# A change to a kernel

A Trainium2 kernel in Tile. Each change is traced through the code before it is run; then its result is given, and at the end why.

## The inputs

From the reference program:

~~~python
D_MODEL = 1024
BATCH = 1
SEQ = 256
DEPTH = 1
DEC_BATCH = 1
DEC_SEQ = 1024
PAST_LEN = 256
GRID_W = 64
N_HEADS = 8
N_KV_HEADS = 2
HEAD_DIM = 64
GROUP = N_HEADS // N_KV_HEADS
ATTN_W = N_HEADS * HEAD_DIM
KV_W = N_KV_HEADS * HEAD_DIM
WINDOW = 128
ATTN_SCALE = HEAD_DIM ** -0.5
ROPE_BASE = 10000.0
ROPE_PAIRS_AXIS = HEAD_DIM // 4
D_RNN = 512
N_RNN_BLOCKS = 8
RNN_BLOCK = D_RNN // N_RNN_BLOCKS
CONV_W = 4
CONV_LEFT = 2
RG_C = 8.0
D_MIX = ATTN_W + D_RNN
D_IN = ATTN_W + 2 * KV_W + 2 * D_RNN
N_MOD = 6
PEER_HEADS = 8
N_KEYS = 128
N_EXPERTS = N_KEYS * N_KEYS
PEER_DQ = 256
PEER_TOPK = 16
PEER_BLOCK = 128
EPS = 1e-6
kernel_name = "hymba_rglru_swa_peer_diffusion_step"
_drawn_inputs = setup_inputs
def setup_inputs(seed: int = 0) -> dict:
    key = jax.random.key(seed)
    ks = jax.random.split(key, 32)
    f32 = jnp.float32
    nrm = lambda k, shape, s: jax.random.normal(k, shape, f32) * s
    a0 = jax.random.uniform(ks[13], (DEPTH, 2, D_RNN), f32, 0.9, 0.999)
    sig = a0 ** (1.0 / RG_C)
    rg_lambda = jnp.log(sig) - jnp.log1p(-sig)
    return {
        "x_prompt": nrm(ks[0], (BATCH, SEQ, D_MODEL), 1.0),
        "x_sample": nrm(ks[1], (DEC_BATCH, DEC_SEQ, D_MODEL), 1.0),
        "cache_k": nrm(ks[2], (DEC_BATCH, DEPTH, PAST_LEN, N_KV_HEADS, HEAD_DIM), 1.0),
        "cache_v": nrm(ks[3], (DEC_BATCH, DEPTH, PAST_LEN, N_KV_HEADS, HEAD_DIM), 1.0),
        "state_rnn": nrm(ks[4], (DEC_BATCH, DEPTH, 2, D_RNN), 0.5),
        "c": nrm(ks[5], (DEC_BATCH, D_MODEL), 1.0),
        "c_ctx": nrm(ks[6], (D_MODEL,), 1.0),
        "w_mod": nrm(ks[7], (DEPTH, D_MODEL, N_MOD * D_MODEL), 0.5 * D_MODEL ** -0.5),
        "b_mod": nrm(ks[8], (DEPTH, N_MOD * D_MODEL), 0.02),
        "g_norm_mix": 1.0 + nrm(ks[9], (DEPTH, D_MODEL), 0.1),
        "g_norm_ffn": 1.0 + nrm(ks[10], (DEPTH, D_MODEL), 0.1),
        "w_in": nrm(ks[11], (DEPTH, D_MODEL, D_IN), D_MODEL ** -0.5),
        "conv_w": nrm(ks[12], (DEPTH, CONV_W, D_RNN), CONV_W ** -0.5),
        "conv_b": nrm(ks[14], (DEPTH, D_RNN), 0.02),
        "rg_w_a": nrm(ks[15], (DEPTH, 2, N_RNN_BLOCKS, RNN_BLOCK, RNN_BLOCK), RNN_BLOCK ** -0.5),
        "rg_b_a": nrm(ks[16], (DEPTH, 2, D_RNN), 0.02),
        "rg_w_i": nrm(ks[17], (DEPTH, 2, N_RNN_BLOCKS, RNN_BLOCK, RNN_BLOCK), RNN_BLOCK ** -0.5),
        "rg_b_i": nrm(ks[18], (DEPTH, 2, D_RNN), 0.02),
        "rg_lambda": rg_lambda,
        "attn_sink": nrm(ks[19], (DEPTH, N_HEADS), 0.5),
        "w_out": nrm(ks[20], (DEPTH, D_MIX, D_MODEL), D_MIX ** -0.5),
        "peer_w_query": nrm(ks[21], (DEPTH, D_MODEL, PEER_HEADS, PEER_DQ), D_MODEL ** -0.5),
        "peer_sub_keys": nrm(ks[22], (DEPTH, PEER_HEADS, 2, N_KEYS, PEER_DQ // 2), (PEER_DQ // 2) ** -0.5),
        "peer_u": nrm(ks[23], (DEPTH, N_EXPERTS, D_MODEL), D_MODEL ** -0.5),
        "peer_v": nrm(ks[24], (DEPTH, N_EXPERTS, D_MODEL), PEER_HEADS ** -0.5),
        "g_final": 1.0 + nrm(ks[25], (D_MODEL,), 0.1),
    }
def setup_inputs(seed=0):
    import zlib
    import numpy as np
    out = dict(_drawn_inputs(seed))
    spreads = {}
    factors = {'cache_k': 5.086,
     'cache_v': 4.367,
     'g_norm_ffn': 3.041,
     'rg_b_a': 8.0,
     'rg_b_i': 7.58,
     'attn_sink': 35.495}
    for name, (base, spread) in spreads.items():
        noise = np.random.default_rng([zlib.crc32(name.encode()), seed]).standard_normal(out[name].shape)
        drawn = base * np.exp(spread * noise) if base else spread * noise
        out[name] = __import__('jax').numpy.asarray(drawn.astype(out[name].dtype))
    for name, factor in factors.items():
        out[name] = (out[name] * factor).astype(out[name].dtype)
    return out
~~~

## The kernel

This version passes the check below.

~~~python
from contextlib import ExitStack
import numpy as np
import concourse.bass as bass
import concourse.tile as tile
from concourse import mybir
from concourse._compat import with_exitstack
F32 = mybir.dt.float32
F32R = mybir.dt.float32r
F16 = mybir.dt.float16
BF16 = mybir.dt.bfloat16
I32 = mybir.dt.int32
U32 = mybir.dt.uint32
AF = mybir.ActivationFunctionType
OP = mybir.AluOpType
AX = mybir.AxisListType
PSUM = bass.MemoryType.PSUM
DRAM = bass.MemoryType.DRAM
P = 128
D = 1024
KD = D // P
S_CTX = 256
S_LAT = 1024
N_CTX = S_CTX // P
N_LAT = S_LAT // P
NT = N_CTX + N_LAT
NH = 8
HD = 64
GRID_W = 64
NEXP = 16384
EPS = 1e-6
BIG = 3.0e38
MASKED = -1.0e30
SCALE = HD ** -0.5
SEGS = [(0, 1, 16), (1, 1, 8), (2, 1, 5), (3, 1, 4), (4, 1, 3), (5, 3, 2), (8, 8, 1)]
NC = sum(n * b for _, n, b in SEGS)
CSTEP = 32768.0
N_DENSE = 0
N_GATHER = N_LAT - N_DENSE
TD = N_DENSE * P
@with_exitstack
def body(ctx: ExitStack, tc: tile.TileContext, i, o):
    nc = tc.nc
    V, A, T, G = nc.vector, nc.scalar, nc.tensor, nc.gpsimd
    def pool(es, name, bufs=1, **kw):
        return es.enter_context(tc.tile_pool(name=name, bufs=bufs, reuse_waits="tile", **kw))
    const = pool(ctx, "const", side="right")
    keep = pool(ctx, "keep", side="right")
    dram = pool(ctx, "dram", space=DRAM)
    def load(name, shape, p=const, dt=F32):
        t = p.tile(shape, dt, name=name)
        nc.sync.dma_start(t, i[name])
        return t
    ident = load("ident", [P, P])
    cvec = load("cvec", [P, KD, 2])
    gmix = load("gmix", [P, KD])
    chan = load("chan", [P, 4, 15])
    sink = load("sink", [P, NH])
    ctab = load("ctab", [P, NC])
    nhalf = const.tile([P, 1], F32, name="nhalf")
    V.memset(nhalf, -0.5)
    nsink = const.tile([P, NH], F32, name="nsink")
    V.tensor_scalar(nsink, sink, -1.0, None, op0=OP.mult)
    x1d = [dram.tile([P, D], F32, name=f"x1d{t}") for t in range(NT)]
    h2d = [dram.tile([P, D], F32, name=f"h2d{t}") for t in range(NT)]
    modd = dram.tile([2, 4 * D], F32, name="modd")
    a1 = const.tile([P, KD, 2], F32, name="a1")
    b1 = const.tile([P, KD, 2], F32, name="b1")
    lru = const.tile([P, 4, 8], F32, name="lru")
    def split(hi, lo, src, eng=None):
        A.activation(hi, src, AF.Copy)
        (eng or V).tensor_tensor(lo, src, hi, op=OP.subtract)
    def mm3(out, lhs, rhs, first, last):
        T.matmul(out, lhs[0], rhs[0], start=first, stop=False)
        T.matmul(out, lhs[0], rhs[1], start=False, stop=False)
        T.matmul(out, lhs[1], rhs[0], start=False, stop=last)
    def rstd_of(ss, p):
        m = p.tile([P, 1], F32, name="rs_m", bufs=3)
        V.tensor_scalar(m, ss, 1.0 / D, EPS, op0=OP.mult, op1=OP.add)
        r = p.tile([P, 1], F32, name="rs_r", bufs=3)
        G.tensor_tensor(r, m, nhalf, op=OP.pow)
        s = p.tile([P, 1], F32, name="rs_s", bufs=3)
        V.tensor_scalar(s, r, r, m, op0=OP.mult, op1=OP.mult)
        V.tensor_scalar(s, s, -0.5, 1.5, op0=OP.mult, op1=OP.add)
        V.tensor_tensor(r, r, s, op=OP.mult)
        return r
    def modulations():
        with ExitStack() as es:
            p1 = pool(es, "mod")
            ps = pool(es, "modp", 2, space=PSUM)
            bmod = load("bmod", [2, 6 * D], p1)
            gffn = load("gffn", [2, D], p1)
            sig = p1.tile([P, KD, 2], F32, name="sig")
            A.activation(sig, cvec, AF.Tanh, scale=0.5)
            V.tensor_scalar(sig, sig, 0.5, 0.5, op0=OP.mult, op1=OP.add)
            V.tensor_tensor(sig, cvec, sig, op=OP.mult)
            modr = p1.tile([2, 6 * D], F32, name="modr")
            for n in range(12):
                w = p1.tile([P, KD, 512], F32, name="w", bufs=4)
                for k in range(0, KD, 4):
                    nc.sync.dma_start(w[:, k:k + 4], i["w_mod"][n, :, k:k + 4])
                p = ps.tile([2, 512], F32, name="p")
                for k in range(KD):
                    T.matmul(p, sig[:, k, :], w[:, k, :], start=(k == 0), stop=(k == KD - 1))
                V.tensor_tensor(modr[:, n * 512:(n + 1) * 512], p, bmod[:, n * 512:(n + 1) * 512], op=OP.add)
                if n == 3:
                    pc = ps.tile([P, 2 * KD, 2], F32, name="pc", bufs=1)
                    for v in range(2 * KD):
                        T.transpose(pc[:, v, :], modr[:, v * P:(v + 1) * P], ident[:2, :2])
                    V.tensor_copy(b1, pc[:, 0:KD])
                    V.tensor_scalar(a1, pc[:, KD:2 * KD], 1.0, None, op0=OP.add)
                    V.tensor_tensor(a1, a1, gmix[:, :, None].to_broadcast([P, KD, 2]), op=OP.mult)
            V.scalar_tensor_tensor(modr[:, 4 * D:5 * D], modr[:, 4 * D:5 * D], 1.0, gffn, op0=OP.add, op1=OP.mult)
            nc.sync.dma_start(modd, modr[:, 2 * D:6 * D])
    def mod_row(t, cond, v):
        nc.sync.dma_start(t, modd[cond:cond + 1, v * D:(v + 1) * D].to_broadcast([P, D]))
        return t
    def lru_constants():
        with ExitStack() as es:
            lt = pool(es, "lt")
            lam = chan[:, :, 9:11]
            z, q, r, acc = (lt.tile([P, 4, 2], F32, name=f"l{n}") for n in range(4))
            V.tensor_scalar(q, lam, -1.0, None, op0=OP.mult)
            V.tensor_tensor(z, lam, q, op=OP.min)
            A.activation(z, z, AF.Exp)
            V.tensor_scalar(r, z, 2.0, None, op0=OP.add)
            V.reciprocal(r, r)
            V.tensor_tensor(z, z, r, op=OP.mult)
            V.tensor_tensor(r, z, z, op=OP.mult)
            V.tensor_scalar(acc, r, 1.0 / 17, 1.0 / 15, op0=OP.mult, op1=OP.add)
            for n in (13, 11, 9, 7, 5, 3, 1):
                V.tensor_tensor(acc, acc, r, op=OP.mult)
                V.tensor_scalar(acc, acc, 1.0 / n, None, op0=OP.add)
            V.tensor_tensor(acc, acc, z, op=OP.mult)
            V.tensor_scalar(q, q, 0.0, None, op0=OP.max)
            V.scalar_tensor_tensor(acc, acc, 2.0, q, op0=OP.mult, op1=OP.add)
            V.tensor_scalar(lru[:, :, 0:2], acc, -4.0, None, op0=OP.mult)
            V.tensor_scalar(lru[:, :, 2:4], acc, 4.0, None, op0=OP.mult)
            V.tensor_scalar(lru[:, :, 4:8], chan[:, :, 5:9], 0.5, None, op0=OP.mult)
    def front(cond):
        lat = cond == 1
        S, n, x_in, pre = ((S_CTX, N_CTX, i["x_prompt"], "c"), (S_LAT, N_LAT, i["x_sample"], "l"))[cond]
        t_0 = N_CTX if lat else 0
        NB = min(512, S)
        with ExitStack() as fs:
            fo = pool(fs, pre + "fo")
            qT = fo.tile([P, 4, S], F32, name="qT")
            gy = fo.tile([P, 4, S], F32, name="gy")
            with ExitStack() as es:
                fi = pool(es, pre + "fi")
                kT = fi.tile([P, S], F32, name="kT")
                vv = fi.tile([P, n, P], F32, name="vv")
                xr = fi.tile([P, 4, S + 3], F32, name="xr")
                project(cond, pre, S, n, x_in, NB, qT, gy, kT, vv, xr)
                if lat:
                    rotate(pre, qT, kT)
                with ExitStack() as e2:
                    lr = pool(e2, pre + "lr")
                    at = pool(e2, pre + "at")
                    ps = pool(e2, pre + "ps", space=PSUM)
                    recur(cond, lr, ps, S, NB, gy, xr)
                    attend(cond, at, ps, S, n, qT, kT, vv)
            finish(cond, pre, S, n, t_0, x_in, qT, gy)
    def project(cond, pre, S, n, x_in, NB, qT, gy, kT, vv, xr):
        lat = cond == 1
        with ExitStack() as es:
            hp = pool(es, pre + "hp")
            ps = pool(es, pre + "pp", 2, space=PSUM)
            hh = hp.tile([P, KD, S], F32R, name="hh")
            hl = hp.tile([P, KD, S], F32R, name="hl")
            for t in range(n):
                ts = slice(t * P, (t + 1) * P)
                x = hp.tile([P, D], F32, name="x", bufs=2)
                nc.sync.dma_start(x, x_in[ts, :])
                f = hp.tile([P, KD, P], F32, name="f", bufs=2)
                ss = hp.tile([P, 1], F32, name="ss", bufs=2)
                A.activation(f.rearrange("p k t -> p (k t)"), x, AF.Square, accum_out=ss)
                rs = rstd_of(ss, hp)
                V.tensor_scalar(x, x, rs, None, op0=OP.mult)
                for kk in range(2):
                    p = ps.tile([P, 4, P], F32, name="tr")
                    for k in range(4):
                        T.transpose(p[:, k, :], x[:, (kk * 4 + k) * P:(kk * 4 + k + 1) * P], ident)
                    for k in range(4):
                        kc = kk * 4 + k
                        A.activation(f[:, kc, :], p[:, k, :], AF.Identity,
                                     scale=a1[:, kc, cond:cond + 1], bias=b1[:, kc, cond:cond + 1])
                split(hh[:, :, ts], hl[:, :, ts], f)
            V.memset(xr[:, :, 0:2], 0.0)
            V.memset(xr[:, :, S + 2:S + 3], 0.0)
            for m in (6, 7, 8, 9, 10, 11, 12, 13, 4, 5, 0, 1, 2, 3):
                w = hp.tile([P, KD, P], F32, name="w", bufs=2)
                nc.sync.dma_start(w, i["w_in"][m])
                wh = hp.tile([P, KD, P], F32R, name="wh", bufs=2)
                wl = hp.tile([P, KD, P], F32R, name="wl", bufs=2)
                split(wh, wl, w)
                for b in range(S // NB):
                    bs = slice(b * NB, (b + 1) * NB)
                    p = ps.tile([P, NB], F32, name="mm", bufs=3)
                    for k in range(KD):
                        mm3(p, (wh[:, k], wl[:, k]), (hh[:, k, bs], hl[:, k, bs]), k == 0, k == KD - 1)
                    if m < 4:
                        A.activation(qT[:, m, bs], p, AF.Copy)
                    elif m == 4:
                        A.activation(kT[:, bs], p, AF.Copy)
                    elif m == 5:
                        vT = hp.tile([P, NB], F32, name="vT", bufs=1)
                        A.activation(vT, p, AF.Copy)
                        pt = ps.tile([P, NB // P, P], F32, name="tr")
                        for t in range(NB // P):
                            T.transpose(pt[:, t, :], vT[:, t * P:(t + 1) * P], ident)
                        V.tensor_copy(vv[:, b * NB // P:(b + 1) * NB // P, :], pt)
                    elif m < 10:
                        A.activation(xr[:, m - 6, 2 + b * NB:2 + (b + 1) * NB], p, AF.Copy)
                    else:
                        A.activation(gy[:, m - 10, bs], p, AF.Gelu_apprx_tanh)
            if not lat:
                pt = ps.tile([P, n, P], F32, name="tr")
                for t in range(n):
                    T.transpose(pt[:, t, :], kT[:, t * P:(t + 1) * P], ident)
                kk = hp.tile([P, n, P], F32, name="kk")
                V.tensor_copy(kk, pt)
                nc.sync.dma_start(o["new_k"].rearrange("(t p) c -> p t c", p=P), kk)
                nc.sync.dma_start(o["new_v"].rearrange("(t p) c -> p t c", p=P), vv)
    def rotate(pre, qT, kT):
        with ExitStack() as es:
            hp = pool(es, pre + "ro")
            ps = pool(es, pre + "rp", 2, space=PSUM)
            cosT = load("cosT", [P, S_LAT], hp)
            sinT = load("sinT", [P, S_LAT], hp)
            swap = load("swap", [P, P], hp)
            for m in (4, 0, 1, 2, 3):
                for b in range(2):
                    bs = slice(b * 512, (b + 1) * 512)
                    src = kT[:, bs] if m == 4 else qT[:, m, bs]
                    p = ps.tile([P, 512], F32, name="mm")
                    T.matmul(p, swap, src, start=True, stop=True)
                    t1 = hp.tile([P, 512], F32, name="t1", bufs=2)
                    V.tensor_tensor(t1, p, sinT[:, bs], op=OP.mult)
                    G.tensor_tensor(src, src, cosT[:, bs], op=OP.mult)
                    V.tensor_tensor(src, src, t1, op=OP.add)
    def recur(cond, st, ps, S, NB, gy, xr):
        lat = cond == 1
        fin = st.tile([P, 4, 2], F32, name="fin")
        for c in range(4):
            xc = st.tile([P, S], F32, name="xc", bufs=2)
            V.tensor_scalar(xc, xr[:, c, 0:S], chan[:, c, 0:1], chan[:, c, 4:5], op0=OP.mult, op1=OP.add)
            for j in range(1, 4):
                V.scalar_tensor_tensor(xc, xr[:, c, j:j + S], chan[:, c, j:j + 1], xc, op0=OP.mult, op1=OP.add)
            hs = []
            for d in range(2):
                wg = st.tile([P, 2, P], F32, name="wg", bufs=2)
                nc.sync.dma_start(wg, i["w_rg"][d, c])
                av = st.tile([P, S], F32, name="av", bufs=2)
                gi = st.tile([P, S], F32, name="gi", bufs=2)
                bv = st.tile([P, S], F32, name=f"bv{d}")
                for b in range(S // NB):
                    bs = slice(b * NB, (b + 1) * NB)
                    for g, dst in ((0, av), (1, gi)):
                        p = ps.tile([P, NB], F32, name="gate", bufs=1)
                        T.matmul(p, wg[:, g, :], xc[:, bs], start=True, stop=True)
                        A.activation(dst[:, bs], p, AF.Tanh, scale=0.5, bias=lru[:, c, 4 + 2 * g + d:5 + 2 * g + d])
                nl = lru[:, c, d:d + 1]
                pl = lru[:, c, 2 + d:3 + d]
                A.activation(bv, av, AF.Tanh, scale=pl, bias=pl)
                A.activation(av, av, AF.Exp, scale=nl, bias=nl)
                tv = st.tile([P, S], F32, name="tv")
                V.tensor_scalar(tv, bv, 2.0, 2.0, op0=OP.mult, op1=OP.add)
                V.reciprocal(tv, tv)
                V.tensor_tensor(bv, bv, tv, op=OP.mult)
                A.activation(bv, bv, AF.Sqrt)
                V.scalar_tensor_tensor(gi, gi, 1.0, xc, op0=OP.add, op1=OP.mult)
                V.tensor_tensor(gi, bv, gi, op=OP.mult)
                init = chan[:, c, 11 + d:12 + d] if lat else 0.0
                if d == 0:
                    V.tensor_tensor_scan(bv, av, gi, init, op0=OP.mult, op1=OP.add)
                else:
                    V.tensor_tensor_scan(bv[:, ::-1], av[:, ::-1], gi[:, ::-1], init, op0=OP.mult, op1=OP.add)
                hs.append(bv)
            if not lat:
                V.tensor_copy(fin[:, c, 0:1], hs[0][:, S - 1:S])
                V.tensor_copy(fin[:, c, 1:2], hs[1][:, 0:1])
            V.tensor_tensor(hs[0], hs[0], hs[1], op=OP.add)
            V.tensor_tensor(gy[:, c, :], hs[0], gy[:, c, :], op=OP.mult)
        if not lat:
            nc.sync.dma_start(o["new_rnn"], fin)
    def attend(cond, st, ps, S, n, qT, kT, vv):
        lat = cond == 1
        base = S_CTX if lat else 0
        if lat:
            kc = load("kcT", [P, S_CTX], st)
            vc = load("vc", [P, 2, P], st)
            maskf = load("maskf", [P, 2, P], st)
            identb = st.tile([P, P], BF16, name="identb")
            V.tensor_copy(identb, ident)
            maskb = st.tile([P, 2, P], BF16, name="maskb")
            V.tensor_copy(maskb, maskf)
        for t in range(n):
            ts = slice(t * P, (t + 1) * P)
            lo, hi = (max(t - 1, 0), min(t + 1, n - 1)) if lat else (0, n - 1)
            W = (hi - lo + 1) * P + base
            H2 = W // 2
            nk = W // P
            for g in range(2):
                gs = slice(g * 64, g * 64 + 64)
                pr = st.tile([P, 4, W], F32, name="pr", bufs=2)
                negm = st.tile([P, 4], F32, name="negm", bufs=2)
                sums = st.tile([P, 4], F32, name="sums", bufs=2)
                den = st.tile([P, 4], F32, name="den", bufs=2)
                for c in range(4):
                    h = g * 4 + c
                    s = ps.tile([P, 2, 512], F32, name="s", bufs=2)
                    qh = qT[gs, c, ts]
                    for bank in range(2):
                        c0, c1 = bank * H2, (bank + 1) * H2
                        mms = []
                        if c0 < base:
                            e = min(c1, base)
                            mms.append((0, e - c0, qh, kc[gs, c0:e]))
                        if c1 > base:
                            b0 = max(c0, base)
                            k0 = lo * P - base
                            mms.append((b0 - c0, H2, qh, kT[gs, k0 + b0:k0 + c1]))
                        if lat:
                            for blk, mi in ((t - 1, 0), (t + 1, 1)):
                                if lo <= blk <= hi:
                                    m0 = base + (blk - lo) * P
                                    b0, e = max(m0, c0), min(m0 + P, c1)
                                    if b0 < e:
                                        mms.append((b0 - c0, e - c0, identb, maskb[:, mi, b0 - m0:e - m0]))
                        for x, (u0, u1, lhs, rhs) in enumerate(mms):
                            T.matmul(s[:, bank, u0:u1], lhs, rhs, start=(x == 0), stop=(x == len(mms) - 1),
                                     skip_group_check=True)
                    V.reduce_max(den[:, c:c + 1], s[:, :, :H2], axis=AX.XY)
                    V.tensor_scalar(negm[:, c:c + 1], den[:, c:c + 1], -SCALE, nsink[:, h:h + 1], op0=OP.mult, op1=OP.min)
                    A.activation(pr[:, c].rearrange("p (b w) -> p b w", b=2), s[:, :, :H2], AF.Exp,
                                 bias=negm[:, c:c + 1], scale=SCALE, accum_out=sums[:, c:c + 1])
                V.tensor_tensor(den, sink[:, g * 4:g * 4 + 4], negm, op=OP.add)
                A.activation(den, den, AF.Exp)
                V.tensor_tensor(den, den, sums, op=OP.add)
                V.reciprocal(den, den)
                for c in range(4):
                    G.tensor_scalar(pr[:, c], pr[:, c], den[:, c:c + 1], None, op0=OP.mult)
                po = ps.tile([P, 4, P], F32, name="po", bufs=1)
                for j in range(nk):
                    pt = ps.tile([P, 4, P], F32, name="pt", bufs=2)
                    for c in range(4):
                        T.transpose(pt[:, c], pr[:, c, j * P:(j + 1) * P], ident)
                    pT = st.tile([P, 4, P], F32, name="pT", bufs=3)
                    A.activation(pT, pt, AF.Copy)
                    if lat and j < 2:
                        vb = vc[:, j, gs]
                    else:
                        vb = vv[:, lo + j - (2 if lat else 0), gs]
                    T.matmul(po[gs], vb, pT, start=(j == 0), stop=(j == nk - 1))
                A.activation(qT[gs, :, ts], po[gs], AF.Copy)
    def finish(cond, pre, S, n, t_0, x_in, qT, gy):
        with ExitStack() as es:
            wp = pool(es, pre + "wo")
            ps = pool(es, pre + "po", 2, space=PSUM)
            ga1, sh2, a2 = (mod_row(wp.tile([P, D], F32, name=f"mod{v}"), cond, v) for v in range(3))
            woh, wol = [], []
            for k in range(KD):
                w = wp.tile([P, D], F32, name="w", bufs=2)
                nc.sync.dma_start(w, i["w_out"][k])
                wh = wp.tile([P, D], F32R, name=f"wh{k}")
                wl = wp.tile([P, D], F32R, name=f"wl{k}")
                split(wh, wl, w)
                woh.append(wh)
                wol.append(wl)
            for t in range(n):
                ts = slice(t * P, (t + 1) * P)
                oh = wp.tile([P, KD, P], F32R, name="oh", bufs=2)
                ol = wp.tile([P, KD, P], F32R, name="ol", bufs=2)
                split(oh[:, 0:4], ol[:, 0:4], qT[:, :, ts])
                split(oh[:, 4:8], ol[:, 4:8], gy[:, :, ts])
                x = wp.tile([P, D], F32, name="x", bufs=2)
                nc.sync.dma_start(x, x_in[ts, :])
                h2 = wp.tile([P, D], F32, name="h2", bufs=2)
                for hf in range(2):
                    cols = slice(hf * 512, (hf + 1) * 512)
                    p = ps.tile([P, 512], F32, name="mm", bufs=3)
                    for k in range(KD):
                        mm3(p, (oh[:, k], ol[:, k]), (woh[k][:, cols], wol[k][:, cols]), k == 0, k == KD - 1)
                    V.tensor_tensor(h2[:, cols], p, ga1[:, cols], op=OP.mult)
                    V.tensor_tensor(x[:, cols], h2[:, cols], x[:, cols], op=OP.add)
                nc.sync.dma_start(x1d[t_0 + t], x)
                ss = wp.tile([P, 1], F32, name="ss", bufs=2)
                A.activation(h2, x, AF.Square, accum_out=ss)
                rs = rstd_of(ss, wp)
                V.scalar_tensor_tensor(h2, x, rs, a2, op0=OP.mult, op1=OP.mult)
                V.tensor_tensor(h2, h2, sh2, op=OP.add)
                nc.sync.dma_start(h2d[t_0 + t], h2)
    def transpose_h2(st, ps, hh, hl, tiles):
        for n, t in enumerate(tiles):
            ts = slice(n * P, (n + 1) * P)
            h2 = st.tile([P, D], F32, name="h2", bufs=2)
            nc.sync.dma_start(h2, h2d[t])
            for kk in range(2):
                p = ps.tile([P, 4, P], F32, name="tr", bufs=2)
                for k in range(4):
                    T.transpose(p[:, k], h2[:, (kk * 4 + k) * P:(kk * 4 + k + 1) * P], ident)
                split(hh[:, kk * 4:kk * 4 + 4, ts], hl[:, kk * 4:kk * 4 + 4, ts], p)
    def retrieve(pre, tiles, sink_of):
        n = len(tiles)
        N = n * P
        nb = -(-N // 512)
        NB = N // nb
        with ExitStack() as es:
            st = pool(es, pre + "r")
            ps = pool(es, pre + "rp", 2, space=PSUM)
            hh = st.tile([P, KD, N], F32R, name="hh")
            hl = st.tile([P, KD, N], F32R, name="hl")
            transpose_h2(st, ps, hh, hl, tiles)
            keys = load("keysT", [P, 16, P], st)
            qs = st.tile([P, 16, N], F32, name="qs")
            for m in range(16):
                w = st.tile([P, KD, P], F32, name="w", bufs=2)
                nc.sync.dma_start(w, i["w_query"][m])
                wh = st.tile([P, KD, P], F32R, name="wh", bufs=2)
                wl = st.tile([P, KD, P], F32R, name="wl", bufs=2)
                split(wh, wl, w)
                for b in range(nb):
                    bs = slice(b * NB, (b + 1) * NB)
                    p = ps.tile([P, NB], F32, name="mm")
                    for k in range(KD):
                        mm3(p, (wh[:, k], wl[:, k]), (hh[:, k, bs], hl[:, k, bs]), k == 0, k == KD - 1)
                    A.activation(qs[:, m, bs], p, AF.Copy)
            for x, t in enumerate(tiles):
                vals = st.tile([P, 16, 16], F32, name="vals", bufs=2)
                idxs = st.tile([P, 16, 16], U32, name="idxs", bufs=2)
                for qd in range(4):
                    s = ps.tile([P, 4, P], F32, name="sc", bufs=3)
                    for j in range(4):
                        T.matmul(s[:, j], qs[:, qd * 4 + j, x * P:(x + 1) * P], keys[:, qd * 4 + j], start=True, stop=True)
                    for j in range(4):
                        v, ix = vals[:, qd * 4 + j], idxs[:, qd * 4 + j]
                        V.max(v[:, 0:8], s[:, j])
                        V.max_index(ix[:, 0:8], v[:, 0:8], s[:, j])
                        rest = st.tile([P, P], F32, name="rest", bufs=2)
                        V.match_replace(out=rest, in_to_replace=v[:, 0:8], in_values=s[:, j], imm_value=-BIG)
                        V.max(v[:, 8:16], rest)
                        V.max_index(ix[:, 8:16], v[:, 8:16], rest)
                sink_of(t, *combine(st, vals, idxs))
    def combine(st, vals, idxs):
        v1, v2 = (vals.rearrange("p (h s) k -> p h s k", s=2)[:, :, s, :] for s in range(2))
        idf = st.tile([P, 16, 16], F32, name="idf")
        V.tensor_copy(idf, idxs)
        i1, i2 = (idf.rearrange("p (h s) k -> p h s k", s=2)[:, :, s, :] for s in range(2))
        V.tensor_scalar(i1, i1, 128.0, 1.0, op0=OP.mult, op1=OP.add)
        cand = st.tile([P, NH, NC], F32, name="cand")
        key = st.tile([P, NH, NC], F32, name="key")
        off = 0
        for a0, na, nb in SEGS:
            for dst, x, y in ((cand, v1, v2), (key, i1, i2)):
                V.tensor_tensor(dst[:, :, off:off + na * nb].rearrange("p h (a b) -> p h a b", b=nb),
                                x[:, :, a0:a0 + na, None].to_broadcast([P, NH, na, nb]),
                                y[:, :, None, 0:nb].to_broadcast([P, NH, na, nb]), op=OP.add)
            off += na * nb
        left = st.tile([P, NH, NC], F32, name="left")
        top = st.tile([P, NH, 16], F32, name="top")
        for h in range(NH):
            V.max(top[:, h, 0:8], cand[:, h, :])
            V.match_replace(out=left[:, h, :], in_to_replace=top[:, h, 0:8], in_values=cand[:, h, :], imm_value=-BIG)
            V.max(top[:, h, 8:16], left[:, h, :])
            V.match_replace(out=left[:, h, :], in_to_replace=top[:, h, 8:16], in_values=left[:, h, :], imm_value=-BIG)
        nm = st.tile([P, NH, 16], F32, name="nm")
        V.tensor_tensor(nm, top, top[:, :, 0:1].to_broadcast([P, NH, 16]), op=OP.subtract)
        A.activation(nm, nm, AF.Exp)
        z = st.tile([P, NH], F32, name="z")
        V.reduce_sum(z, nm, axis=AX.X)
        V.reciprocal(z, z)
        V.tensor_tensor(cand, cand, top[:, :, 0:1].to_broadcast([P, NH, NC]), op=OP.subtract)
        A.activation(cand, cand, AF.Exp)
        V.tensor_tensor(cand, cand, z[:, :, None].to_broadcast([P, NH, NC]), op=OP.mult)
        flat = lambda x: x.rearrange("p h c -> p (h c)")
        ctb = ctab[:, None, :].to_broadcast([P, NH, NC])
        parts = [key]
        for n in range(2):
            bits = st.tile([P, NH, NC], I32, name="bits")
            if n == 0:
                V.tensor_scalar(bits, cand.bitcast(I32), 15, None, op0=OP.logical_shift_right)
            else:
                V.tensor_scalar(bits, cand.bitcast(I32), 32767, None, op0=OP.bitwise_and)
            pf = st.tile([P, NH, NC], F32, name=f"pf{n}")
            V.tensor_copy(pf, bits)
            V.tensor_scalar(pf, pf, 1.0, None, op0=OP.add)
            parts.append(pf)
        got = []
        for n, part in enumerate(parts):
            V.tensor_tensor(part, part, ctb, op=OP.add)
            V.scalar_tensor_tensor(flat(part), flat(left), -0.5 * BIG, flat(part), op0=OP.is_le, op1=OP.mult)
            srt = st.tile([P, NH, 16], F32, name="srt")
            for h in range(NH):
                V.max(srt[:, h, 0:8], part[:, h, :])
                rest = st.tile([P, NC], F32, name="rest2", bufs=2)
                V.match_replace(out=rest, in_to_replace=srt[:, h, 0:8], in_values=part[:, h, :], imm_value=0.0)
                V.max(srt[:, h, 8:16], rest)
            w = st.tile([P, NH, 16], I32, name=f"wi{n}")
            V.tensor_scalar(srt, srt, -1.0, None, op0=OP.add)
            V.tensor_copy(w, srt)
            V.tensor_scalar(w, w, NEXP - 1 if n == 0 else 32767, None, op0=OP.bitwise_and)
            got.append(w.rearrange("p h k -> p (h k)"))
        return got
    def weight_of(gw, hi, lo):
        V.tensor_scalar(hi, hi, 15, None, op0=OP.logical_shift_left)
        V.tensor_tensor(gw.bitcast(I32), hi, lo, op=OP.bitwise_or)
    picks = {}
    def to_gather(t, eid, hi, lo):
        e = keep.tile([P, P], I32, name=f"eid{t}")
        V.tensor_copy(e, eid)
        gw = keep.tile([P, P], F32, name=f"gw{t}")
        weight_of(gw, hi, lo)
        picks[t] = (e, gw)
    gat = pool(ctx, "gat", side="right")
    NROW = 6
    KB = 16
    def row():
        return gat.tile([P, D], F32, name="row", bufs=NROW)
    def final(t, cond, y):
        ga2 = mod_row(row(), cond, 3)
        x1 = row()
        nc.sync.dma_start(x1, x1d[t])
        V.tensor_tensor(y, y, ga2, op=OP.mult)
        V.tensor_tensor(x1, y, x1, op=OP.add)
        ss = gat.tile([P, 1], F32, name="ss", bufs=2)
        A.activation(ga2, x1, AF.Square, accum_out=ss)
        rs = rstd_of(ss, gat)
        gfin = row()
        nc.sync.dma_start(gfin, i["gfin"][None, :].to_broadcast([P, D]))
        V.scalar_tensor_tensor(x1, x1, rs, gfin, op0=OP.mult, op1=OP.mult)
        if cond:
            nc.sync.dma_start(o["y_sample"][(t - N_CTX) * P:(t - N_CTX + 1) * P, :], x1)
        else:
            nc.sync.dma_start(o["y_prompt"][t * P:(t + 1) * P, :], x1)
    def mix(t):
        eid, gw = picks[t]
        h2 = gat.tile([P, D], F32, name="h2")
        nc.sync.dma_start(h2, h2d[t])
        acc = gat.tile([P, D], F32, name="acc")
        for b in range(P // KB):
            act = gat.tile([P, KB], F32, name="act", bufs=2)
            for j in range(KB):
                k = b * KB + j
                u = row()
                G.indirect_dma_start(out=u, out_offset=None, in_=i["peer_u"],
                                     in_offset=bass.IndirectOffsetOnAxis(ap=eid[:, k:k + 1], axis=0))
                V.scalar_tensor_tensor(u, u, 1.0, h2, op0=OP.mult, op1=OP.mult, accum_out=act[:, j:j + 1])
            w = gat.tile([P, KB], F32, name="w", bufs=2)
            A.activation(w, act, AF.Gelu_apprx_tanh)
            V.tensor_tensor(w, w, gw[:, b * KB:(b + 1) * KB], op=OP.mult)
            for j in range(KB):
                k = b * KB + j
                v = row()
                G.indirect_dma_start(out=v, out_offset=None, in_=i["peer_v"],
                                     in_offset=bass.IndirectOffsetOnAxis(ap=eid[:, k:k + 1], axis=0))
                if k == 0:
                    V.tensor_scalar(acc, v, w[:, j:j + 1], None, op0=OP.mult)
                else:
                    V.scalar_tensor_tensor(acc, v, w[:, j:j + 1], acc, op0=OP.mult, op1=OP.add)
        final(t, int(t >= N_CTX), acc)
    modulations()
    lru_constants()
    front(0)
    retrieve("c", range(N_CTX), to_gather)
    front(1)
    for t in range(N_CTX):
        mix(t)
    retrieve("g", range(N_CTX, N_CTX + 4), to_gather)
    retrieve("h", range(N_CTX + 4, N_CTX + 8), to_gather)
    for t in range(N_CTX, NT):
        mix(t)
def rope_tables():
    rows = S_LAT // GRID_W
    row = np.repeat(np.arange(rows, dtype=np.float32), GRID_W)
    col = np.tile(np.arange(GRID_W, dtype=np.float32), rows)
    na = HD // 4
    inv = np.power(np.float32(10000.0), -np.arange(na, dtype=np.float32) / np.float32(na)).astype(np.float32)
    ang = np.concatenate([row[:, None] * inv, col[:, None] * inv], axis=-1).astype(np.float32)
    cos, sin = np.cos(ang).T, np.sin(ang).T
    return (np.concatenate([cos] * 4).astype(np.float32),
            np.concatenate([-sin, sin, -sin, sin]).astype(np.float32))
def layout(x):
    f = np.float32
    c = np.ascontiguousarray
    a = {}
    a["ident"] = np.eye(P, dtype=f)
    sw = np.zeros((P, P), f)
    for m in range(P):
        sw[m ^ 32, m] = 1.0
    a["swap"] = sw
    q, k = np.arange(P)[:, None], np.arange(P)[None, :]
    a["maskf"] = c(np.stack([np.where(k >= q, 0.0, MASKED), np.where(k <= q, 0.0, MASKED)], 1).astype(f))
    a["ctab"] = c(np.broadcast_to(np.arange(NC, dtype=f) * f(CSTEP), (P, NC)))
    a["cosT"], a["sinT"] = (c(t) for t in rope_tables())
    cond = np.stack([x["c_ctx"], x["c"][0]], -1)
    a["cvec"] = c(cond.reshape(KD, P, 2).transpose(1, 0, 2))
    a["bmod"] = c(np.broadcast_to(x["b_mod"][0], (2, 6 * D)))
    a["gmix"] = c(x["g_norm_mix"][0].reshape(KD, P).T)
    a["gffn"] = c(np.broadcast_to(x["g_norm_ffn"][0], (2, D)))
    a["gfin"] = c(x["g_final"])
    rows = [x["conv_w"][0], x["conv_b"][0][None], x["rg_b_a"][0], x["rg_b_i"][0], x["rg_lambda"][0],
            x["state_rnn"][0, 0], np.zeros((2, 512), f)]
    a["chan"] = c(np.concatenate(rows).reshape(15, 4, P).transpose(2, 1, 0))
    a["sink"] = c(np.broadcast_to(x["attn_sink"][0], (P, NH)))
    a["w_mod"] = c(x["w_mod"][0].reshape(KD, P, 12, 512).transpose(2, 1, 0, 3))
    heads = [h for m in range(4) for h in (m, m + 4)]
    w_in = x["w_in"][0]
    wq = w_in[:, :512].reshape(D, NH, HD)[:, heads].reshape(D, 512)
    w_in = np.concatenate([wq, w_in[:, 512:]], 1)
    a["w_in"] = c(w_in.reshape(KD, P, 14, P).transpose(2, 1, 0, 3))
    w_out = x["w_out"][0]
    wo = np.concatenate([w_out[:512].reshape(NH, HD, D)[heads].reshape(512, D), w_out[512:]])
    a["w_out"] = c(wo.reshape(KD, P, D))
    rg = np.zeros((2, 4, P, 2, P), f)
    for g, name in enumerate(("rg_w_a", "rg_w_i")):
        w = x[name][0].reshape(2, 4, 2, 64, 64)
        rg[:, :, :64, g, :64] = w[:, :, 0]
        rg[:, :, 64:, g, 64:] = w[:, :, 1]
    a["w_rg"] = rg
    a["w_query"] = c(x["peer_w_query"][0].reshape(KD, P, 16, P).transpose(2, 1, 0, 3))
    a["keysT"] = c(x["peer_sub_keys"][0].reshape(16, P, P).transpose(2, 0, 1))
    a["kcT"] = c(x["cache_k"][0, 0].reshape(S_CTX, P).T)
    a["vc"] = c(x["cache_v"][0, 0].reshape(2, P, P).transpose(1, 0, 2))
    a["x_prompt"] = c(x["x_prompt"][0])
    a["x_sample"] = c(x["x_sample"][0])
    a["peer_u"] = c(x["peer_u"][0])
    a["peer_v"] = c(x["peer_v"][0])
    return a
OUTS = {"y_prompt": (S_CTX, D), "y_sample": (S_LAT, D), "new_k": (S_CTX, P), "new_v": (S_CTX, P), "new_rnn": (P, 4, 2)}
def kernel(**inputs):
    import concourse.bacc as bacc
    from concourse.bass_utils import run_bass_kernel_spmd
    nc = bacc.Bacc("TRN2", target_bir_lowering=False, num_devices=1)
    arrays = layout({k: np.asarray(v) for k, v in inputs.items()})
    i = {n: nc.dram_tensor(f"in_{n}", a.shape, mybir.dt.from_np(a.dtype), kind="ExternalInput").ap()
         for n, a in arrays.items()}
    o = {n: nc.dram_tensor(f"out_{n}", s, F32, kind="ExternalOutput").ap() for n, s in OUTS.items()}
    with tile.TileContext(nc) as tc:
        body(tc, i, o)
    r = run_bass_kernel_spmd(nc, [{f"in_{n}": a for n, a in arrays.items()}], core_ids=[0])
    g = {n: r.results[0][f"out_{n}"] for n in OUTS}
    return (g["y_prompt"].reshape(1, S_CTX, D), g["y_sample"].reshape(1, S_LAT, D),
            g["new_k"].reshape(1, 1, S_CTX, 2, HD), g["new_v"].reshape(1, 1, S_CTX, 2, HD),
            g["new_rnn"].transpose(2, 1, 0).reshape(1, 1, 2, 512))
~~~

## The check

Each version is built for the chip and then run in the instruction-level simulator with its race detector on. The run must end, and the outputs must be finite and agree with the reference within bounds. A version can fail by a data race, a semaphore race, a deadlock, NaN or inf, wrong values, a read of memory that it has not written, or a refusal by the build. The simulator fills memory that was never written with NaN and refuses most reads of bytes that still belong to an earlier tile. Tile gives a tile its slot at its first write; tiles of one tag take their slots in the order in which the code first writes them, while other ready work may be reordered; a deadlock over slots is found when the kernel is built.

## Change 1, to the kernel above

~~~diff
--- before.py
+++ after.py
@@ -34,9 +34,12 @@
 SEGS = [(0, 1, 16), (1, 1, 8), (2, 1, 5), (3, 1, 4), (4, 1, 3), (5, 3, 2), (8, 8, 1)]
 NC = sum(n * b for _, n, b in SEGS)
 CSTEP = 32768.0
-N_DENSE = 0
+N_DENSE = 5
 N_GATHER = N_LAT - N_DENSE
 TD = N_DENSE * P
+N_RES = 2
+GROUP = 4
+G_SCALE = 32768.0
 @with_exitstack
 def body(ctx: ExitStack, tc: tile.TileContext, i, o):
     nc = tc.nc
@@ -400,7 +403,7 @@
                 for k in range(4):
                     T.transpose(p[:, k], h2[:, (kk * 4 + k) * P:(kk * 4 + k + 1) * P], ident)
                 split(hh[:, kk * 4:kk * 4 + 4, ts], hl[:, kk * 4:kk * 4 + 4, ts], p)
-    def retrieve(pre, tiles, sink_of):
+    def retrieve(pre, tiles, consumer):
         n = len(tiles)
         N = n * P
         nb = -(-N // 512)
@@ -408,28 +411,31 @@
         with ExitStack() as es:
             st = pool(es, pre + "r")
             ps = pool(es, pre + "rp", 2, space=PSUM)
-            hh = st.tile([P, KD, N], F32R, name="hh")
-            hl = st.tile([P, KD, N], F32R, name="hl")
-            transpose_h2(st, ps, hh, hl, tiles)
             keys = load("keysT", [P, 16, P], st)
             qs = st.tile([P, 16, N], F32, name="qs")
-            for m in range(16):
-                w = st.tile([P, KD, P], F32, name="w", bufs=2)
-                nc.sync.dma_start(w, i["w_query"][m])
-                wh = st.tile([P, KD, P], F32R, name="wh", bufs=2)
-                wl = st.tile([P, KD, P], F32R, name="wl", bufs=2)
-                split(wh, wl, w)
-                for b in range(nb):
-                    bs = slice(b * NB, (b + 1) * NB)
-                    p = ps.tile([P, NB], F32, name="mm")
-                    for k in range(KD):
-                        mm3(p, (wh[:, k], wl[:, k]), (hh[:, k, bs], hl[:, k, bs]), k == 0, k == KD - 1)
-                    A.activation(qs[:, m, bs], p, AF.Copy)
+            with ExitStack() as e2:
+                sq = pool(e2, pre + "rq")
+                hh = sq.tile([P, KD, N], F32R, name="hh")
+                hl = sq.tile([P, KD, N], F32R, name="hl")
+                transpose_h2(sq, ps, hh, hl, tiles)
+                for m in range(16):
+                    w = sq.tile([P, KD, P], F32, name="w", bufs=2)
+                    nc.sync.dma_start(w, i["w_query"][m])
+                    wh = sq.tile([P, KD, P], F32R, name="wh", bufs=2)
+                    wl = sq.tile([P, KD, P], F32R, name="wl", bufs=2)
+                    split(wh, wl, w)
+                    for b in range(nb):
+                        bs = slice(b * NB, (b + 1) * NB)
+                        p = ps.tile([P, NB], F32, name="mm")
+                        for k in range(KD):
+                            mm3(p, (wh[:, k], wl[:, k]), (hh[:, k, bs], hl[:, k, bs]), k == 0, k == KD - 1)
+                        A.activation(qs[:, m, bs], p, AF.Copy)
+            take = consumer(es, ps)
             for x, t in enumerate(tiles):
                 vals = st.tile([P, 16, 16], F32, name="vals", bufs=2)
                 idxs = st.tile([P, 16, 16], U32, name="idxs", bufs=2)
                 for qd in range(4):
-                    s = ps.tile([P, 4, P], F32, name="sc", bufs=3)
+                    s = ps.tile([P, 4, P], F32, name="sc")
                     for j in range(4):
                         T.matmul(s[:, j], qs[:, qd * 4 + j, x * P:(x + 1) * P], keys[:, qd * 4 + j], start=True, stop=True)
                     for j in range(4):
@@ -440,7 +446,7 @@
                         V.match_replace(out=rest, in_to_replace=v[:, 0:8], in_values=s[:, j], imm_value=-BIG)
                         V.max(v[:, 8:16], rest)
                         V.max_index(ix[:, 8:16], v[:, 8:16], rest)
-                sink_of(t, *combine(st, vals, idxs))
+                take(t, x, *combine(st, vals, idxs))
     def combine(st, vals, idxs):
         v1, v2 = (vals.rearrange("p (h s) k -> p h s k", s=2)[:, :, s, :] for s in range(2))
         idf = st.tile([P, 16, 16], F32, name="idf")
@@ -505,12 +511,130 @@
         V.tensor_scalar(hi, hi, 15, None, op0=OP.logical_shift_left)
         V.tensor_tensor(gw.bitcast(I32), hi, lo, op=OP.bitwise_or)
     picks = {}
-    def to_gather(t, eid, hi, lo):
-        e = keep.tile([P, P], I32, name=f"eid{t}")
-        V.tensor_copy(e, eid)
-        gw = keep.tile([P, P], F32, name=f"gw{t}")
-        weight_of(gw, hi, lo)
-        picks[t] = (e, gw)
+    def to_gather(es, ps):
+        def take(t, x, eid, hi, lo):
+            e = keep.tile([P, P], I32, name=f"eid{t}")
+            V.tensor_copy(e, eid)
+            gw = keep.tile([P, P], F32, name=f"gw{t}")
+            weight_of(gw, hi, lo)
+            picks[t] = (e, gw)
+        return take
+    gd = dram.tile([64, P, max(TD, P), 2], F32, name="gd")
+    TB = 16
+    SB = 64
+    def to_dense(es, ps):
+        gb = pool(es, "gb")
+        iota = gb.tile([P, P], F16, name="iota")
+        iof = load("iota", [P, P], gb)
+        V.tensor_copy(iota, iof)
+        four = "p t (k j) -> p t k j"
+        def pairs(t, ts):
+            return t[:, ts, None, :].to_broadcast([P, TB, 64, 2])
+        def take(t, x, eid, hi, lo):
+            gw = gb.tile([P, P], F32, name="gw")
+            weight_of(gw, hi, lo)
+            k1i = gb.tile([P, P], I32, name="k1i")
+            V.tensor_scalar(k1i, eid, 7, None, op0=OP.logical_shift_right)
+            V.tensor_scalar(eid, eid, 127, None, op0=OP.bitwise_and)
+            k1 = gb.tile([P, P], F32, name="k1")
+            k2 = gb.tile([P, P], F32, name="k2")
+            V.tensor_copy(k1, k1i)
+            V.tensor_copy(k2, eid)
+            p = ps.tile([P, 4, P], F32, name="tr")
+            for n, src in enumerate((k1, k2, gw)):
+                T.transpose(p[:, n], src, ident)
+            k1t, k2t, gh, gl = (gb.tile([P, P, 2], F16, name=f"tw{n}") for n in range(4))
+            both = lambda n: p[:, n, :, None].to_broadcast([P, P, 2])
+            A.activation(k1t, both(0), AF.Copy)
+            A.activation(k2t, both(1), AF.Copy)
+            A.activation(gh, both(2), AF.Copy, scale=G_SCALE)
+            V.scalar_tensor_tensor(gl, both(2), G_SCALE, gh, op0=OP.mult, op1=OP.subtract)
+            for sb in range(P // SB):
+                stg = gb.tile([P, 64, SB, 2], F32, name="stg", bufs=2)
+                for tb in range(sb * SB, (sb + 1) * SB, TB):
+                    ts = slice(tb, tb + TB)
+                    o1, o2, oh = (gb.tile([P, TB, P], F16, name=f"oh{n}", bufs=2) for n in range(3))
+                    io = iota[:, None, :].to_broadcast([P, TB, P]).rearrange(four, j=2)
+                    V.tensor_tensor(o1.rearrange(four, j=2), io, pairs(k1t, ts), op=OP.is_equal)
+                    V.tensor_tensor(o2.rearrange(four, j=2), io, pairs(k2t, ts), op=OP.is_equal)
+                    V.tensor_tensor(oh.rearrange(four, j=2), o2.rearrange(four, j=2), pairs(gh, ts), op=OP.mult)
+                    V.tensor_tensor(o2.rearrange(four, j=2), o2.rearrange(four, j=2), pairs(gl, ts), op=OP.mult)
+                    for q in range(0, TB, 4):
+                        p = ps.tile([P, 4, P], F32, name="g")
+                        for r in range(4):
+                            T.matmul(p[:, r], o1[:, q + r], oh[:, q + r], start=True, stop=False)
+                            T.matmul(p[:, r], o1[:, q + r], o2[:, q + r], start=False, stop=True)
+                        u = tb - sb * SB + q
+                        A.activation(stg.rearrange("p g t j -> p t g j")[:, u:u + 4],
+                                     p.rearrange("p t (g j) -> p t g j", j=2), AF.Copy, scale=1.0 / G_SCALE)
+                c0 = x * P + sb * SB
+                nc.sync.dma_start(gd[:, :, c0:c0 + SB, :].rearrange("g p t j -> p g t j"), stg)
+        return take
+    def dense(tiles):
+        nb = -(-TD // 512)
+        NB = TD // nb
+        with ExitStack() as es:
+            st = pool(es, "de")
+            hh = st.tile([P, KD, TD], F32R, name="hh")
+            hl = st.tile([P, KD, TD], F32R, name="hl")
+            with ExitStack() as e2:
+                tp = pool(e2, "dt")
+                transpose_h2(tp, pool(e2, "dtp", 2, space=PSUM), hh, hl, tiles)
+            wk = pool(es, "dw")
+            ps = pool(es, "dp", space=PSUM)
+            res = [[ps.tile([P, 512], F32, name=f"res{x}{hf}") for hf in range(2)] for x in range(N_RES)]
+            acc = [st.tile([P, D], F32, name=f"acc{x}") for x in range(N_RES, N_DENSE)]
+            for c0 in range(0, P, GROUP):
+                group = []
+                for c in range(c0, c0 + GROUP):
+                    u = wk.tile([P, KD, P], F32, name="u", bufs=2)
+                    nc.sync.dma_start(u, i["ut"][c])
+                    uh = wk.tile([P, KD, P], F32R, name="uh", bufs=2)
+                    ul = wk.tile([P, KD, P], F32R, name="ul", bufs=2)
+                    split(uh, ul, u, G)
+                    v = wk.tile([P, D], F32, name="v", bufs=2)
+                    nc.sync.dma_start(v, i["peer_v"].rearrange("(a b) d -> b a d", b=P)[c])
+                    vh = wk.tile([P, D], F32R, name="vh", bufs=GROUP + 1)
+                    vl = wk.tile([P, D], F32R, name="vl", bufs=GROUP + 1)
+                    split(vh, vl, v)
+                    if c % 2 == 0:
+                        gt = wk.tile([P, TD, 2], F32, name="gt", bufs=2)
+                        nc.sync.dma_start(gt, gd[c // 2])
+                    a = wk.tile([P, TD], F32, name="a", bufs=2)
+                    for b in range(nb):
+                        bs = slice(b * NB, (b + 1) * NB)
+                        p = ps.tile([P, NB], F32, name="u", bufs=2)
+                        for k in range(KD):
+                            mm3(p, (uh[:, k], ul[:, k]), (hh[:, k, bs], hl[:, k, bs]), k == 0, k == KD - 1)
+                        A.activation(a[:, bs], p, AF.Gelu_apprx_tanh)
+                    V.tensor_tensor(a, a, gt[:, :, c % 2], op=OP.mult)
+                    ah = wk.tile([P, TD], F32R, name="ah", bufs=GROUP + 1)
+                    al = wk.tile([P, TD], F32R, name="al", bufs=GROUP + 1)
+                    split(ah, al, a)
+                    group.append((c, ah, al, vh, vl))
+                for x in range(N_DENSE):
+                    xs = slice(x * P, (x + 1) * P)
+                    for hf in range(2):
+                        cols = slice(hf * 512, (hf + 1) * 512)
+                        p = res[x][hf] if x < N_RES else ps.tile([P, 512], F32, name="rot", bufs=2)
+                        for c, ah, al, vh, vl in group:
+                            first = c == (0 if x < N_RES else c0)
+                            last = c == (P - 1 if x < N_RES else c0 + GROUP - 1)
+                            mm3(p, (ah[:, xs], al[:, xs]), (vh[:, cols], vl[:, cols]), first, last)
+                        if x >= N_RES:
+                            y = acc[x - N_RES][:, cols]
+                            if c0 == 0:
+                                V.tensor_copy(y, p)
+                            else:
+                                V.tensor_tensor(y, p, y, op=OP.add)
+            for x, t in enumerate(tiles):
+                if x < N_RES:
+                    y = row()
+                    for hf in range(2):
+                        A.activation(y[:, hf * 512:(hf + 1) * 512], res[x][hf], AF.Copy)
+                else:
+                    y = acc[x - N_RES]
+                final(t, 1, y)
     gat = pool(ctx, "gat", side="right")
     NROW = 6
     KB = 16
@@ -565,9 +689,12 @@
     front(1)
     for t in range(N_CTX):
         mix(t)
-    retrieve("g", range(N_CTX, N_CTX + 4), to_gather)
-    retrieve("h", range(N_CTX + 4, N_CTX + 8), to_gather)
-    for t in range(N_CTX, NT):
+    gt = range(N_CTX, N_CTX + N_GATHER)
+    dt = range(N_CTX + N_GATHER, NT)
+    retrieve("g", gt, to_gather)
+    retrieve("d", dt, to_dense)
+    dense(dt)
+    for t in gt:
         mix(t)
 def rope_tables():
     rows = S_LAT // GRID_W
@@ -623,6 +750,8 @@
     a["vc"] = c(x["cache_v"][0, 0].reshape(2, P, P).transpose(1, 0, 2))
     a["x_prompt"] = c(x["x_prompt"][0])
     a["x_sample"] = c(x["x_sample"][0])
+    a["iota"] = c(np.broadcast_to(np.arange(P, dtype=f), (P, P)))
+    a["ut"] = c(x["peer_u"][0].reshape(P, P, KD, P).transpose(1, 3, 2, 0))
     a["peer_u"] = c(x["peer_u"][0])
     a["peer_v"] = c(x["peer_v"][0])
     return a
~~~

### Trace

1. Hunks in diff order.
 - Constants: `N_DENSE = 5`, so `N_GATHER` is 3 and `TD` is 640. `N_RES`, `GROUP` and `G_SCALE` are new.
 - `retrieve`: takes `consumer`. `hh`, `hl`, `w`, `wh`, `wl` and `h2` move into an inner pool `sq`. `sc` drops from 3 to 2 banks. `take(t, x, ...)` replaces `sink_of`.
 - `to_gather`: becomes a factory with the same body.
 - `gd`: new DRAM tile of 64 x P x 640 x 2.
 - `to_dense`: new pool `gb` (one buffer by default), PSUM tags `tr` and `g`, and SBUF names `iota`, `gw`, `k1i`, `k1`, `k2`, `tw*`, `stg`, `oh*`.
 - `dense`: pools `de`, `dt`, `dtp`, `dw`, `dp`.
 - Driver: `g` takes tiles 2..4, `d` takes tiles 5..9, then `dense`, then `mix` for 2..4.
 - `layout`: new inputs `iota` (P x P fp32) and `ut`.

2. `retrieve` shapes. "c": N = 256, nb = 1. "g": N = 384, nb = 1, NB = 384, which is 1536 bytes of a bank. "d": N = 640, `nb = -(-640 // 512)` = 2, NB = 320, slices 0:320 and 320:640. All 640 columns of `qs` are covered. The scoring reads `x * P:(x + 1) * P` with x up to 4, ending at 640. In bounds.

3. PSUM in "d": `mm` 2, `tr` 2 (bufs=2 in `transpose_h2`, pool default 2 in `take`), `sc` 2, `g` 2. That is 8 banks of 8. In `dense`, after `dtp` closes: `res` 4, `u` 2, `rot` 2, again 8. Both fit exactly.

4. SBUF in "d", in bytes.
 - Pool `st`: keys 8192, qs 40960, vals and idxs 4096, rest 1024, idf 1024, cand, key and left 4800, top and nm 1024, z 32, bits 1600, pf 3200, srt 512, rest2 400, wi 1536. Sum about 68400.
 - Inner `rq`: 40960 for hh and hl, 24576 for the weights, 8192 for h2, so 73728.
 - It closes before `gb`: stg 2 x 32768, oh 6 x 4096, tw 2048, small ones about 2800. Sum about 95000.
 - Right side: const about 1400, keep 5 x 1024, gat about 33060, so about 39600.
 - The larger total is about 203000 against about 212,800. It fits.

5. SBUF in `dense`: hh and hl 40960, acc 3 x 4096 = 12288. `dw`: u, uh, ul and v 4 x 8192 = 32768, vh and vl 10 x 4096 = 40960, gt 2 x 5120 = 10240, a 5120, ah and al 10 x 2560 = 25600, so 114688. With the right side at 39548 the sum is 207484, leaving about 5,000. It fits, with little to spare.

6. Which slots does `to_dense` use at its very start? The lines are `iota = gb.tile([P, P], F16, name="iota")`, then `iof = load("iota", [P, P], gb)`, then `V.tensor_copy(iota, iof)`. Inside `load`, the line is `t = p.tile(shape, dt, name=name)`. With these arguments it is `gb.tile([P, P], F32, name="iota")`. Both tiles are therefore named `iota` in the same pool.

7. Does the name act as the tag? The tiles `wh{k}` and `wl{k}` of `finish` are made from one expression each in a one-buffer pool and stay live together, told apart by name alone. `z, q, r, acc` are made likewise with `l{n}`. Repeated calls with `name="tr"` from different lines must rotate over the same banks for PSUM to fit. So the name is the tag, and the two `iota` tiles share one tag with different shapes in bytes, sized to the larger.

8. How many slots has that tag? `gb = pool(es, "gb")` takes `bufs=1`, and neither tile call passes `bufs`. One slot of 512 bytes.

9. First writes in code order. The F16 tile is requested first but has no write yet, so it holds nothing. The DMA in `load` is the first write of tag `iota`, and the F32 tile takes the only slot. The next first write is `V.tensor_copy(iota, iof)`, whose destination is the F16 tile and needs a slot. The F32 tile can release its slot only after its last reader, and its last reader is this same copy. The copy waits on a release that waits on the copy.

10. Could another ordering avoid it? Giving the slot to the F16 tile first would require the copy to run before the DMA whose bytes it reads. The data dependency forbids that. No other instruction reads `iof`, and a second slot does not exist. The cycle stands on every schedule. `retrieve("d", dt, to_dense)` calls `consumer(es, ps)` unconditionally, so the path is taken.

11. Is the same pattern present elsewhere? In `attend`, `maskf` is loaded and copied to `maskb`, and `ident` to `identb`, with different names. In `dense`, the PSUM tag `u` and the SBUF tag `u` are in different pools, `dp` and `dw`. `keysT`, `kcT` and `vc` have no namesakes. Only `iota` collides.

12. Remaining places in `take`. `both` reads `p` late, but all its uses precede the rebinding of `p` in the q loop. Transposes 0..2 fill `p[:, 0:3]`, and only those are read. The row scale 32768 times a softmax weight at most 1 stays below the fp16 maximum. `stg` index u runs 0..60 in fours for each of the two sb blocks, covering 64 tokens. The `gd` columns run to 4 * 128 + 64 + 64 = 640, so all the columns that `dense` reads are written.

13. `dense` rotation: `vh`, `vl`, `ah` and `al` keep 4 live with 5 buffers. `gt` for c = 0, 1 is one tile and for c = 2, 3 another, with 2 buffers. `res` groups start at c == 0 and stop at c == 127, each tile in its own bank, so no `start` clears another group's bits. `rot` groups start at c0 and are evacuated each round. GpSimd in `split(uh, ul, u, G)` reads SBUF only, which respects the Trainium skill's PSUM page, since GpSimd cannot touch PSUM. `ut` as [a, d, k, b] matches `u[:, k]` as lhsT with experts on columns.

14. Weighing. Space, banks, operands and arithmetic close. The single-slot `iota` tag makes a cycle between the copy's destination and its source, certain on every schedule and found while the slots are assigned at build, before any simulated value exists. The forecast is a slot deadlock.

Verdict before the run: it deadlocks (chance of passing: 4 in 100).

### Result

The version deadlocked.

~~~text
DeadlockException: Deadlock detected!
Tile h2_29915 (needed by I-29916, InstDMACopy from kernel.py::662) is waiting for a slot of tag 'h2' (without tag= or offset=, a tile's tag is its name) of pool 'gat' (bufs=1); all of that tag's slots are held by h2_28580.
Tile iota_11501 (needed by I-11504, InstTensorCopy from kernel.py::529) is waiting for a slot of tag 'iota' (without tag= or offset=, a tile's tag is its name) of pool 'gb' (bufs=1); all of that tag's slots are held by iota_11502.
Tile tw0_12535 (needed by I-12539, InstActivation from kernel.py::548) is waiting for a slot of tag 'tw0' (without tag= or offset=, a tile's tag is its name) of pool 'gb' (bufs=1); all of that tag's slots are held by tw0_11826.
Tile tr_13949 (needed by I-13950, InstMatmult from kernel.py::545) is waiting for a slot of tag 'tr' (without tag= or offset=, a tile's tag is its name) of pool 'drp' (bufs=2); all of that tag's slots are held by tr_12531, tr_13240.
Tile k1_14654 (needed by I-14656, InstTensorCopy from kernel.py::541) is waiting for a slot of tag 'k1' (without tag= or offset=, a tile's tag is its name) of pool 'gb' (bufs=1); all of that tag's slots are held by k1_13945.
Tile k2_14655 (needed by I-14657, InstTensorCopy from kernel.py::542) is waiting for a slot of tag 'k2' (without tag= or offset=, a tile's tag is its name) of pool 'gb' (bufs=1); all of that tag's slots are held by k2_13946.
Tile gw_14648 (needed by I-14650, InstTensorTensor from kernel.py::512) is waiting for a slot of tag 'gw' (without tag= or offset=, a tile's tag is its name) of pool 'gb' (bufs=1); all of that tag's slots are held by gw_13939.
If the tiles on a line above must be live at the same time, raise bufs= for their tag or give some of them another tag.
  line 767, in kernel: with tile.TileContext(nc) as tc:
~~~

## Trying a fix

Step 9 found it: `iota_11501`, the F16 destination of copy `I-11504`, waits for the one slot of tag `iota` in `gb`, held by `iota_11502`, the loaded F32 source that this copy must read. The repair gives the F16 tile its own tag; `load` needs the input's name.

~~~diff
--- before.py
+++ after.py
@@ -525,5 +525,5 @@
     def to_dense(es, ps):
         gb = pool(es, "gb")
-        iota = gb.tile([P, P], F16, name="iota")
+        iota = gb.tile([P, P], F16, name="iotah")
         iof = load("iota", [P, P], gb)
         V.tensor_copy(iota, iof)
~~~

With tags `iotah` and `iota`, source and destination hold separate slots, so the copy can run and the later waits on `tw0`, `tr`, `k1`, `k2` and `gw` can drain. The new tag adds 256 bytes to `gb`, inside the roughly 9900 left there. The main risk is a fault hidden behind the deadlock, in `dense`, whose space is within about 5,000 bytes of the limit, or in the fp16 weights; the recounted banks, shapes and expert indices close. Chance of passing: 85 in 100.

The patched version passed the check.

The pass confirms that the separate tag removes the deadlock and that the follow-on waits drain. The patch cures the fault for the check, gives up no part of the change and adds no order; it was not run on a chip. The printed tiles leave about 9,700 bytes before the new 256 and about 5,000 in `dense`; both still fit. No other printed place needs mending.

## Why change 1 failed

Without tag= or offset=, a tile's tag is its name, as the message states, and a slot is freed only after its holder's last use. An instruction that reads one tile and first writes another therefore needs two slots if both share a tag. Before the change no pair had this form: in `attend`, `maskf` is loaded and `maskb` written, so source and destination had separate tags.

On a chip. The build stops while the instructions are being ordered, so no program exists and nothing reaches a chip.

The trace in hindsight. Steps 6 to 10 decided it: the hidden name inside `load`, name as tag, one buffer, first write by the DMA, and a copy that needs both tiles. Recounted, the sums 68400 and 73728 of step 4 hold. Its small tiles in `gb` come to 2560 rather than about 2800, which leaves more room. Step 5's right side is 12 bytes short even before padding: the printed tiles of `const`, `keep` and `gat` come to 1372, 5120 and 33068, or 39560, which makes 207496 before Tile rounds each tile up to 32 bytes, with about 5,000 left after it. Its conclusion that the tiles fit stands. Step 13 writes `ut` as [a, d, k, b]; with experts numbered as in the `(a b)` of `peer_v`, `transpose(1, 3, 2, 0)` makes it [b, d, k, a], so `ut[c]` fixes b and has a on its columns, as `v` has a on its partitions. The match that the step concludes stands. Step 7 inferred that name is tag from repeated names; the message states it. The trace foresaw one waiting tag and did not follow the stall to `tw0`, `tr` and `gat`'s `h2`. The patched version differs only in the name, so its pass bears out the conclusions of steps 2 to 5, 12 and 13 on space, banks and values as far as the check tests them.

To carry over. When a change makes a tile beside one from a helper that names its tile after its argument, compare the names within the pool. If more tiles of a tag must be live at one time than it has slots, as when one instruction reads one tile of a one-buffer tag and first writes another, the build deadlocks.
